# A change to a kernel

A Trainium2 kernel in Tile for eight cores. Each change is traced through the code before it is run; then its result is given, and at the end why.

## The inputs

From the reference program:

~~~python
D_MODEL = 1024
BATCH = 1
SEQ = 2048
DEPTH = 1
CHUNK = 64
D_MIX = D_MODEL
HEAD_DIM = 64
NORM_EPS = 1e-6
RWKV_WIDTH = D_MIX // 2
RWKV_HEADS = RWKV_WIDTH // HEAD_DIM
DECAY_LORA = 32
ICLR_LORA = 32
GATE_LORA = 96
RWKV_COLS = 3 * RWKV_WIDTH + DECAY_LORA + ICLR_LORA + GATE_LORA
GN_EPS = 64e-5
ATT_WIDTH = D_MIX - RWKV_WIDTH
ATT_Q_HEADS = ATT_WIDTH // HEAD_DIM
ATT_KV_HEADS = 2
ATT_GROUP = ATT_Q_HEADS // ATT_KV_HEADS
WINDOW = 128
WINDOW_CHUNKS = WINDOW // CHUNK
KEY_BAND = WINDOW_CHUNKS * CHUNK
ATT_COLS = (ATT_Q_HEADS + 2 * ATT_KV_HEADS) * HEAD_DIM
IN_COLS = RWKV_COLS + ATT_COLS
REL_BUCKETS = 32
REL_MAX_DIST = 128
NEG_INF = -1e30
N_GROUPS = 4
EXPERTS_PER_GROUP = 8
N_EXPERTS = N_GROUPS * EXPERTS_PER_GROUP
TOP_K = 2
D_EXPERT = D_MODEL // 2
ROW_BLOCK = 128
kernel_name = "hybrid_rwkv7_swa_sink_hmoe_block"
~~~

The reference program's inputs, by name, type and shape, before any split over the cores:

~~~text
x: bfloat16 [1, 2048, 1024]
c: bfloat16 [1, 1024]
ada_w: bfloat16 [1, 1024, 6144]
ada_b: bfloat16 [1, 6144]
norm1_g: bfloat16 [1, 1024]
w_in: bfloat16 [1, 1024, 2464]
rwkv_shift_mix: bfloat16 [1, 1696]
rwkv_w0: bfloat16 [1, 512]
rwkv_w2: bfloat16 [1, 32, 512]
rwkv_a0: bfloat16 [1, 512]
rwkv_a2: bfloat16 [1, 32, 512]
rwkv_g2: bfloat16 [1, 96, 512]
rwkv_k_k: bfloat16 [1, 512]
rwkv_k_a: bfloat16 [1, 512]
rwkv_r_k: bfloat16 [1, 8, 64]
rwkv_ln_w: bfloat16 [1, 512]
rwkv_ln_b: bfloat16 [1, 512]
q_norm_g: bfloat16 [1, 64]
k_norm_g: bfloat16 [1, 64]
attn_sinks: bfloat16 [1, 8]
rel_bias: bfloat16 [32, 8]
w_out: bfloat16 [1, 1024, 1024]
norm2_g: bfloat16 [1, 1024]
router_grp_w: bfloat16 [1, 1024, 4]
router_grp_b: bfloat16 [1, 4]
router_exp_w: bfloat16 [1, 1024, 32]
router_exp_b: bfloat16 [1, 32]
exp_w1: bfloat16 [1, 32, 1024, 512]
exp_w3: bfloat16 [1, 32, 1024, 512]
exp_w2: bfloat16 [1, 32, 512, 1024]
~~~

## The kernel

This version passes the check below. Parts that the changes do not touch are left out, as marked.

~~~python
import numpy as np
import ml_dtypes
import concourse.bass as bass
from concourse import mybir
from concourse.kernels.custom_comms.mesh import (
    tile_mesh_allgather_device,
    tile_mesh_alltoall_device,
)
F32, BF, I32, U32 = mybir.dt.float32, mybir.dt.bfloat16, mybir.dt.int32, mybir.dt.uint32
AF = mybir.ActivationFunctionType
OP = mybir.AluOpType
AX = mybir.AxisListType
GROUPS = [list(range(8))]
DBG = False
STOP = 99
LN20 = float(np.log(2.0**20))
C0 = float(0.5 * np.exp(-0.5))
NBLK = 39
NUNC = 16
NEG = -1e30
def input_shard_spec():
    ax = ("core_a", "core_b", "hbm")
    return {"ada_w": (None, None, ax), "ada_b": (None, ax)}
def _bucket(rel):
    half, exact = 16, 8
    b = np.where(rel > 0, half, 0)
    n = np.abs(rel)
    nf = np.maximum(n, 1).astype(np.float32)
    import math
    large = exact + (np.log(nf / np.float32(exact)) / np.float32(math.log(128 / exact)) * np.float32(half - exact)).astype(np.int32)
    large = np.minimum(large, half - 1)
    return b + np.where(n < exact, n, large)
def _consts():
    s = np.arange(128)[:, None]
    t = np.arange(128)[None, :]
    same = (s // 64) == (t // 64)
    strict = (same & (s < t)).astype(np.float32)
    incl = (same & (s <= t)).astype(np.float32)
# ... lines 39 to 47 left out
    iota = np.tile(np.arange(128)[None], (128, 1))
# ... lines 49 to 56 left out
def kernel(tc, ins, outs):
    nc = tc.nc
    PE, V, S, G = nc.tensor, nc.vector, nc.scalar, nc.gpsimd
    out = outs[0]
    pid = nc.partition_id()
    def T(pool, shape, dt, name, **kw):
        return pool.tile(list(shape), dt, name=name, tag=kw.pop("tag", name), **kw)
    def dump(name, ap, shape, dt):
        if DBG:
            d = nc.dram_tensor("dbg_" + name, list(shape), dt)
            nc.sync.dma_start(d[:], ap)
    cbf_np, cf_np, oh_np, flag_np = _consts()
    cbf_d = nc.inline_tensor(cbf_np, name="c_bf")
# ... lines 70 to 72 left out
    evc = [0]
    def evac(o, i):
        evc[0] += 1
        if evc[0] % 2:
            V.tensor_copy(o, i)
        else:
            S.copy(o, i)
    def mm(o, l, r, start, stop, **kw):
        PE.matmul(o, lhsT=l, rhs=r, start=start, stop=stop, **kw)
    from contextlib import ExitStack
    with ExitStack() as st:
        per = st.enter_context(tc.tile_pool(name="per", bufs=1))
        ap_ = st.enter_context(tc.tile_pool(name="ap", bufs=2, space=bass.MemoryType.PSUM))
        yps = [None]
        pps = [tc.alloc_tile_pool(name="pp", bufs=6, space=bass.MemoryType.PSUM)]
        def PS(name, dt=F32, alt=False, yb=False):
            if yb:
                return yps[0].tile([128, 512], dt, name=name, tag="yb")
            return (ap_ if alt else pps[0]).tile([128, 512 if dt == F32 else 1024], dt, name=name, tag="alt" if alt else "mm")
# ... lines 92 to 94 left out
        dumpc = T(per, [128, 1], F32, "dumpc")
        idb = cbf[:, 0:128]
        mask4 = cbf[:, 128:640]
        lvl = [cbf[:, 640 + 128 * i: 768 + 128 * i] for i in range(6)]
# ... lines 99 to 104 left out
        x_own = T(per, [128, 2, 1024], BF, "x_own")
        gt2r = T(per, [128, 1024], F32, "gt2r")
        wr = T(per, [128, 8, 36], BF, "wr")
        modT = T(per, [128, 48], F32, "modT")
# ... lines 109 to 111 left out
        tmp_pool = st.enter_context(tc.tile_pool(name="tmp", bufs=2))
        mix = tc.alloc_tile_pool(name="mix", bufs=1)
        stB = tc.alloc_tile_pool(name="stB", bufs=1, side="right")
        wkP = tc.alloc_tile_pool(name="wkP", bufs=1)
        stQ = tc.alloc_tile_pool(name="stQ", bufs=1)
        st1 = tc.alloc_tile_pool(name="st1", bufs=1)
# ... lines 118 to 123 left out
        flagc = T(stB, [128, 1], F32, "flagc")
        nc.sync.dma_start(prow0[0:8], ins["c"][0].rearrange("(k p) -> k p", p=128))
        S.dma_start(prow0[8:14], ins["ada_b"][0].rearrange("(k p) -> k p", p=128))
        nc.sync.dma_start(cbf[:], cbf_d[:])
        nc.sync.dma_start(x_own[:], xrow[bass.ds(pid * 256, 256), :].rearrange("(j p) d -> p j d", p=128))
        nc.sync.dma_start(x_h[:], xrow[bass.ds((pid * 256 + 1984) % 2048, 64), :])
        S.dma_start(prow0[14:22], ins["norm1_g"][0].rearrange("(k p) -> k p", p=128))
        S.dma_start(prow0[22:30], ins["norm2_g"][0].rearrange("(k p) -> k p", p=128))
        nc.sync.dma_start(ada[:, 0:4], adav[:, 0:4])
        nc.sync.dma_start(ada[:, 4:8], adav[:, 4:8])
        G.dma_start(cf[:], cf_d[:])
        G.dma_start(flagc[:], flag_d[bass.ds(pid, 1), :].rearrange("o p -> p o"))
        mhalf = T(per, [128, 3], F32, "mhalf")
        G.memset(mhalf[:], -0.5)
# ... lines 138 to 141 left out
        o = 12
        for n_, c_ in [("rwkv_w0", 4), ("rwkv_a0", 4), ("rwkv_k_k", 4), ("rwkv_k_a", 4)]:
            G.dma_start(prow1[o:o + c_], ins[n_][0].rearrange("(k p) -> k p", p=128))
            o += c_
        wv = ins["w_in"][0].rearrange("(k p) n -> p k n", p=128)
        for c_ in ((1024, 1696), (512, 1024)):
            nc.sync.dma_start(w_in[:, :, c_[0]:c_[1]], wv[:, :, c_[0]:c_[1]])
        W2A = T(stB, [64, 4, 2, 128], BF, "W2A")
        V.memset(W2A[:], 0.0)
        nc.sync.dma_start(W2A[0:32, :, 0, :], ins["rwkv_w2"][0].rearrange("l (i n) -> l i n", i=4))
        nc.sync.dma_start(W2A[32:64, :, 1, :], ins["rwkv_a2"][0].rearrange("l (i n) -> l i n", i=4))
        g2 = T(stB, [96, 512], BF, "g2")
        nc.sync.dma_start(g2[:], ins["rwkv_g2"][0])
        p0 = PS("p0", BF)
        PE.transpose(p0[:, 0:30], prow0[:], idb[0:30, 0:30])
        pc0 = T(stB, [128, 30], F32, "pc0")
        V.tensor_copy(pc0[:], p0[:, 0:30])
        sc_t = T(st1, [128, 8], F32, "sc_t")
        S.activation(sc_t[:], pc0[:, 0:8], AF.Tanh, scale=0.5)
        V.tensor_scalar(sc_t[:], sc_t[:], 0.5, 0.5, OP.mult, OP.add)
        V.tensor_mul(sc_t[:], sc_t[:], pc0[:, 0:8])
# ... lines 163 to 172 left out
        V.tensor_add(mloc[:], pav[:, :, 1], mloc[:])
        tile_mesh_allgather_device(tc, modT[:].rearrange("p (r f) -> p r f", r=8), mloc[:],
                                   "R p f -> S p R f", replica_groups=GROUPS)
        V.tensor_copy(w_in[:, 0, bass.ds(0, 2, step=1696)], modT[:, 0:2])
        for c_ in ((0, 512), (1696, 2464)):
            nc.sync.dma_start(w_in[:, :, c_[0]:c_[1]], wv[:, :, c_[0]:c_[1]])
        lnw = T(mix, [128, 512], BF, "lnw")
        lnb = T(mix, [128, 512], BF, "lnb")
# ... lines 181 to 183 left out
        rb = T(per, [128, 36], BF, "rb")
        nc.sync.dma_start(lnw[:], ins["rwkv_ln_w"][0:1].broadcast_to([128, 512]))
        nc.sync.dma_start(lnb[:], ins["rwkv_ln_b"][0:1].broadcast_to([128, 512]))
        nc.sync.dma_start(relb[:], ins["rel_bias"][:])
        nc.sync.dma_start(oh[:], oh_d[:])
        for hh in range(2):
            nc.sync.dma_start(sinkc[hh * 64:hh * 64 + 64, :],
                        ins["attn_sinks"][0].rearrange("(i a) -> a i", a=2)[hh:hh + 1].broadcast_to([64, 4]),
                        allow_slow_non_contiguous=True)
        nc.sync.dma_start(wr[:, :, 0:4], ins["router_grp_w"][0].rearrange("(k p) n -> p k n", p=128))
        nc.sync.dma_start(wr[:, :, 4:36], ins["router_exp_w"][0].rearrange("(k p) n -> p k n", p=128))
        nc.sync.dma_start(rb[:, 0:4], ins["router_grp_b"][0:1].broadcast_to([128, 4]))
        nc.sync.dma_start(rb[:, 4:36], ins["router_exp_b"][0:1].broadcast_to([128, 32]))
        zt = T(wkP, [128, 512], BF, "zt")
        G.memset(zt[:], 0.0)
        V.tensor_scalar(zt[:, 0:1], w_in[:, 7, 2463:2464], 0.0, None, OP.mult)
        dense = nc.dram_tensor("dense", [2176 * 1024], BF)
        dense_rows = dense[:].rearrange("(r d) -> r d", d=1024)
        nc.sync.dma_start(dense[:].rearrange("(p t d) -> p t d", p=128, d=512), zt[:].unsqueeze(1).broadcast_to([128, 34, 512]))
        ss = T(st1, [128, 3], F32, "ss")
        V.memset(ss[:], 1024.0)
# ... lines 205 to 229 left out
        for k in range(8):
            px = PS("px")
            sl = slice(k * 128, (k + 1) * 128)
            for q in range(2):
                mm(px[:, 0:64], x_h[:, sl], dg[0:64, 2, q, 0:64], q == 0, q == 1)
# ... lines 235 to 241 left out
        for k in range(8):
            V.tensor_scalar(hT[:, k, 0:64], xT[:, k, 0:64], G1f[:, k:k + 1], sh1f[:, k:k + 1], OP.mult, OP.add)
            if k % 2:
                V.tensor_scalar(hT[:, k, 64:320], xT[:, k, 64:320], G1[:, k:k + 1], modT[:, k:k + 1], OP.mult, OP.add)
            else:
                S.activation(hT[:, k, 64:320], xT[:, k, 64:320], AF.Identity, bias=modT[:, k:k + 1], scale=G1[:, k:k + 1])
        st1.release()
        st1 = tc.alloc_tile_pool(name="st1b", bufs=1, reuse_waits="tile")
        hTl = T(stB, [128, 8, 320], BF, "hTl")
# ... lines 251 to 256 left out
        p1 = PS("p1", BF)
        PE.transpose(p1[:, 0:64], prow1[:], idb[0:64, 0:64])
        pc = T(mix, [128, 36], F32, "pc")
        V.tensor_copy(pc[:], p1[:, 0:36])
# ... lines 261 to 273 left out
        V.memset(mh1[:], -0.5)
        def project(cols, tok, name):
            ps = PS(name)
            m = cols.stop - cols.start
            n = tok.stop - tok.start
            for k in range(8):
                mm(ps[0:m, 0:n], w_in[:, k, cols], hT[:, k, tok], k == 0, k == 7)
            return ps
        def shift(ps, m, col, o):
            t_ = tmp_pool.tile([128, 256], F32, name="sh", tag="sh")
            S.activation(t_[0:m], ps[0:m, 0:256], AF.Copy, scale=pc[0:m, col:col + 1])
            V.scalar_tensor_tensor(o, ps[0:m, 1:257], pomm[0:m, col:col + 1], t_[0:m], OP.mult, OP.add)
        lo = T(stB, [64, 256], BF, "lo")
        lof = T(stB, [64, 256], BF, "lof")
        ps = project(slice(1536, 1600), slice(63, 320), "plo")
# ... lines 289 to 292 left out
        ps = project(slice(1600, 1696), slice(63, 320), "pgl")
# ... lines 294 to 346 left out
        AR = T(wkP, [128, 4, 2, 2, 128], BF, "AR")
# ... lines 348 to 383 left out
        AKV = T(wkP, [128, 2, 8, 2, 64], BF, "AKV")
        Bk = T(wkP, [128, 2, 8, 64], BF, "Bk")
        Kk = T(wkP, [128, 2, 8, 64], BF, "Kk")
        Vt = T(wkP, [128, 2, 8, 64], BF, "Vt")
        def ttok(src, dst):
            ps = PS("ptt", BF)
            for j in range(2):
                for i in range(4):
                    PE.transpose(ps[:, (j * 4 + i) * 128:(j * 4 + i + 1) * 128], src(i, j), idb)
            pv = ps[:].rearrange("p (j h n) -> p j h n", j=2, h=8)
            for j in range(2):
                evac(dst(j), pv[:, j])
# ... lines 396 to 400 left out
        wk = tc.alloc_tile_pool(name="wk", bufs=1, reuse_waits="tile")
        X = T(wk, [128, 16, 4, 128], BF, "X")
# ... lines 403 to 420 left out
        TT = T(wk, [128, 16, 128], BF, "TT")
        P1 = T(wk, [128, 16, 128], BF, "P1")
        def b4(ap):
            return ap.unsqueeze(1).broadcast_to([128, 4, 128])
        for q in range(4):
# ... lines 426 to 432 left out
        for l in range(1, 6):
            bb = 2 ** l
            def half(ap, w):
                return ap.rearrange("p u (k w b) -> p (u k) w b", w=2, b=bb)[:, :, w, :]
            for q in range(4):
# ... lines 438 to 458 left out
        yp = tc.alloc_tile_pool(name="yp", bufs=1, space=bass.MemoryType.PSUM, reuse_waits="tile")
        pps[0] = tc.alloc_tile_pool(name="pp2", bufs=4, space=bass.MemoryType.PSUM, reuse_waits="tile")
        ps = PS("ptt", BF)
# ... lines 462 to 473 left out
        WU = T(wkP, [128, 2, 8, 2, 64], BF, "WU")
# ... lines 475 to 485 left out
        NM = T(mix, [128, 4, 4, 64], BF, "NM")
# ... lines 487 to 547 left out
        ps = PS("pva", alt=True)
# ... lines 549 to 554 left out
        for i2 in range(2):
            pn = PS("pnq", alt=True)
            mm(pn[:], bones, qsq[:, 2 * i2:2 * i2 + 2].rearrange("p a t -> p (a t)"), True, True)
            S.activation(qi[:, 2 * i2:2 * i2 + 2].rearrange("p a t -> p (a t)"), pn[:], AF.Ln, scale=1.0 / 64, bias=eps6[:])
        for g in range(2):
            pn = PS("pnk", alt=True)
            mm(pn[:, 0:320], bones, ksq[:, g], True, True)
            S.activation(ki[:, g], pn[:, 0:320], AF.Ln, scale=1.0 / 64, bias=eps6[:])
        S.activation(qi[:], qi[:], AF.Exp, scale=-0.5)
        S.activation(ki[:], ki[:], AF.Exp, scale=-0.5)
        qbd = T(stQ, [128, 16, 2, 64], F32, "qbd")
        G.memset(qbd[:], 0.0)
        khat = T(stQ, [128, 2, 320], F32, "khat")
        for hh in range(2):
            r_ = slice(hh * 64, hh * 64 + 64)
            G.tensor_tensor(qbd[r_, :, hh, :], qf[r_].rearrange("p i (c t) -> p (i c) t", c=4),
                            qi[r_].rearrange("p i (c t) -> p (i c) t", c=4), OP.mult)
        G.tensor_tensor(khat[:], kaf[:], ki[:], OP.mult)
        scr = nc.dram_tensor("relscr", [4, 128 * 191], BF)
        bsb = T(stQ, [128, 4, 191], BF, "bsb")
        for i in range(4):
# ... lines 576 to 579 left out
            evac(bsb[:, i], pr[:, 0:191])
        nc.sync.dma_start(scr[:].rearrange("i (p n) -> p i n", n=191), bsb[:])
        biast = T(stQ, [128, 2, 4, 128], BF, "biast")
        for hh in range(2):
            o_ = hh * 64 * 191 + 63
            nc.sync.dma_start(biast[hh * 64:hh * 64 + 64, 1],
                              scr[:, o_:o_ + 190 * 64].rearrange("i (q w) -> q i w", w=190)[:, :, 0:128])
        negm = T(mix, [128, 1], F32, "negm")
        V.tensor_scalar(negm[:], flagc[:], 1.0, -NEG, OP.subtract, OP.mult)
        V.tensor_copy(biast[:, 0], biast[:, 1])
        V.tensor_scalar(biast[:, 0, :, 0:64], biast[:, 1, :, 0:64], negm[:], None, OP.add)
        stB.release()
        p2 = tc.alloc_tile_pool(name="p2", bufs=1, side="right", reuse_waits="tile")
        at = tc.alloc_tile_pool(name="at", bufs=4, side="right", reuse_waits="tile")
        allm = T(p2, [128, 9, 768], BF, "allm")
        G.memset(allm[:, 0], 0.0)
        tile_mesh_allgather_device(tc, allm[:, 1:9], mine[:].rearrange("p i n -> p (i n)"),
                                   "R p f -> S p R f", replica_groups=GROUPS)
        yb = [yp.tile([128, 2, 4, 64], F32, name="yb%d" % p_, tag="yb%d" % p_) for p_ in range(2)]
        first = [True, True]
# ... lines 600 to 607 left out
        for j in range(2):
            ps = PS("prq")
            for h in range(8):
                i, p_ = h // 2, slice((h % 2) * 64, (h % 2) * 64 + 64)
                mm(ps[p_, i * 128:(i + 1) * 128], WU[:, j, h, 0], X[:, j * 8 + h, 1], True, True)
            V.tensor_add(RqT[:, :, j], ps[:].rearrange("p (i t) -> p i t", i=4), AR[:, :, j, 1])
# ... lines 614 to 640 left out
        for c in range(4):
# ... lines 642 to 645 left out
            lg = T(at, [128, 4, 128], F32, "lg")
            V.tensor_add(lg[:], ps[:].rearrange("p (i k) -> p i k", i=4), biast[:, 0 if c == 0 else 1])
            mx = T(at, [128, 4], F32, "mx")
            V.tensor_reduce(mx[:], lg[:], AX.X, OP.max)
# ... lines 650 to 656 left out
        for c in range(4):
# ... lines 658 to 665 left out
            for i in range(4):
                PE.transpose(pt[:, i * 128:(i + 1) * 128], pr_[:, i], idb)
            prT = T(at, [128, 4, 128], BF, "prT")
            S.copy(prT[:], pt[:, 0:512].rearrange("p (i q) -> p i q", i=4))
            po = PS("po", alt=True)
            for i in range(4):
                for hh in range(2):
                    mm(po[hh * 64:hh * 64 + 64, i * 64:(i + 1) * 64], Vb[:, c, (i // 2) * 64:(i // 2) * 64 + 64],
                       prT[:, i, hh * 64:hh * 64 + 64], True, True)
            S.copy(yT[:, 4:8, c * 64:(c + 1) * 64], po[:, 0:256].rearrange("p (i t) -> p i t", i=4))
        at.release()
        wk.release()
        stQ.release()
        wkP.release()
        w13p = tc.alloc_tile_pool(name="w13p", bufs=1, side="right", reuse_waits="tile")
        lt = tc.alloc_tile_pool(name="lt", bufs=1, reuse_waits="tile")
        w_out = T(lt, [128, 8, 1024], BF, "w_out")
        nc.sync.dma_start(w_out[:], ins["w_out"][0].rearrange("(k p) n -> p k n", p=128))
        w13 = T(w13p, [128, 8, 8, 2, 256], BF, "w13")
        V.tensor_copy(w13[:, :, 0, :, 0:1], allm[:, 8, 64:80].rearrange("p (m w) -> p m w", w=2).unsqueeze(3))
        pr4 = pid // 2
        hcol = (pid % 2) * 256
        for mh in range(2):
            for w_, nm in enumerate(("exp_w1", "exp_w3")):
                src = ins[nm][0].rearrange("(m f) d n -> f m d n", f=4)[bass.ds(pr4, 1), mh * 4:mh * 4 + 4, :, bass.ds(hcol, 256)]
                for m_ in range(4):
                    nc.sync.dma_start(w13[:, mh * 4 + m_, :, w_, :], src[:, m_].rearrange("o (k p) n -> p (o k) n", p=128))
        def rowb(dst, col):
            for h_ in range(2):
                pr = PS("prow")
                for k in range(4):
                    kk_ = h_ * 4 + k
                    PE.matmul(pr[:, k * 128:(k + 1) * 128], lhsT=col[:, kk_:kk_ + 1].broadcast_to([128, 128]),
                              rhs=idf, start=True, stop=True)
                evac(dst[:, h_ * 512:(h_ + 1) * 512], pr[:])
        gt1r = T(lt, [128, 1024], F32, "gt1r")
        G2r = T(lt, [128, 1024], F32, "G2r")
        sh2r = T(lt, [128, 1024], F32, "sh2r")
        x1 = T(p2, [128, 2, 1024], F32, "x1")
        rowb(gt1r, modT[:, 16:24])
        rowb(G2r, G2c)
        rowb(sh2r, modT[:, 24:32])
        rowb(gt2r, modT[:, 40:48])
        wrf = T(lt, [128, 8, 36], F32, "wrf")
        V.tensor_copy(wrf[:], wr[:])
# ... lines 711 to 716 left out
        for c in range(4):
            j, t_ = c // 2, slice((c % 2) * 64, (c % 2) * 64 + 64)
            for h in range(8):
                par, i = h % 2, h // 2
                p_ = slice(par * 64, par * 64 + 64)
                mm(yb[par][t_, j, i], RqT[p_, i, j, t_], Sl[p_, c, i * 64:(i + 1) * 64], False, True, skip_group_check=True)
        yc = T(lt, [128, 2, 4, 2, 64], F32, "yc")
# ... lines 724 to 744 left out
        for j in range(2):
            for i in range(4):
                PE.transpose(pt[:, (i * 2 + j) * 128:(i * 2 + j + 1) * 128], ytok[:, j, i * 128:(i + 1) * 128], idb)
        evac(yT[:, 0:4], pt[:].rearrange("p (i t) -> p i t", i=4))
        dump("yT", yT[:], [128, 8, 256], BF)
        for j in range(2):
            for n in range(2):
                ps = PS("pop")
                ns = slice(n * 512, (n + 1) * 512)
                for kx, k in enumerate((4, 5, 6, 7, 0, 1, 2, 3)):
                    mm(ps[:], yT[:, k, j * 128:(j + 1) * 128], w_out[:, k, ns], kx == 0, kx == 7)
                V.tensor_tensor(x1[:, j, ns], ps[:], gt1r[:, ns], OP.mult)
                G.tensor_tensor(x1[:, j, ns], x1[:, j, ns], x_own[:, j, ns], OP.add)
        dump("x1", x1[:], [128, 2, 1024], F32)
        x1T = T(lt, [128, 8, 256], F32, "x1T")
        for k in range(8):
            ps = PS("px1")
            for j in range(2):
                PE.transpose(ps[:, j * 128:(j + 1) * 128], x1[:, j, k * 128:(k + 1) * 128], idf)
            evac(x1T[:, k], ps[:, 0:256])
        ss2 = T(lt, [128, 2], F32, "ss2")
        rs2 = T(lt, [128, 2], F32, "rs2")
        junk2 = T(lt, [128, 1024], BF, "junk2", tag="ytok")
        for j in range(2):
            S.activation(junk2[:], x1[:, j], AF.Square, accum_out=ss2[:, j:j + 1])
        V.tensor_scalar(ss2[:], ss2[:], 1.0 / 1024, 1e-6, OP.mult, OP.add)
        G.tensor_tensor(rs2[:], ss2[:], mhalf[:, 0:2], OP.pow)
        h2b = T(p2, [128, 2, 1024], BF, "h2b")
        for j in range(2):
            xs = T(lt, [128, 1024], F32, "xs%d" % j)
            V.scalar_tensor_tensor(xs[:], x1[:, j], rs2[:, j:j + 1], G2r[:], OP.mult, OP.mult)
            (G if j else V).tensor_tensor(h2b[:, j], xs[:], sh2r[:], OP.add)
        lgt = T(lt, [128, 2, 40], F32, "lgt")
        V.memset(lgt[:], -3e38)
        ps = PS("prt")
        for j in range(2):
            for k in range(8):
                PE.matmul(ps[:, j * 36:(j + 1) * 36], lhsT=x1T[:, k, j * 128:(j + 1) * 128], rhs=wrg[:, k],
                          start=(k == 0), stop=(k == 7))
        Gt = T(p2, [128, 2, 32], F32, "Gt")
        for j in range(2):
            V.scalar_tensor_tensor(lgt[:, j, 0:4], ps[:, j * 36:j * 36 + 4], rs2[:, j:j + 1], rcst[:, 0:4], OP.mult, OP.add)
# ... lines 787 to 802 left out
        V.tensor_copy(gif[:], gi8[:, :, 0])
        V.tensor_tensor(goh[:], gif[:].unsqueeze(2).broadcast_to([128, 2, 4]),
                        iota[:, 0:4].unsqueeze(1).broadcast_to([128, 2, 4]), OP.is_equal)
        V.tensor_scalar(goh[:], goh[:], 1.0, -NEG, OP.subtract, OP.mult)
        for j in range(2):
            V.tensor_tensor(lgt[:, j, 8:40].rearrange("p (g e) -> p g e", g=4), lgt[:, j, 8:40].rearrange("p (g e) -> p g e", g=4),
                            goh[:, j].unsqueeze(2).broadcast_to([128, 4, 8]), OP.add)
            V.max(e8[:, j], lgt[:, j, 8:40])
            V.max_index(ei8[:, j], e8[:, j], lgt[:, j, 8:40])
        V.tensor_copy(eif[:], ei8[:, :, 0:2])
        V.tensor_tensor(ge_[:], lgt[:, :, 0:4], g8[:, :, 0:1].broadcast_to([128, 2, 4]), OP.subtract)
        S.activation(ge_[:], ge_[:], AF.Exp)
        V.tensor_reduce(gs[:], ge_[:], AX.X, OP.add)
        V.reciprocal(gs[:], gs[:])
        V.tensor_sub(ed[:], e8[:, :, 1], e8[:, :, 0])
        S.activation(ed[:], ed[:], AF.Exp)
        V.tensor_scalar(ww[:, :, 0], ed[:], 1.0, None, OP.add)
        V.reciprocal(ww[:, :, 0], ww[:, :, 0])
        V.tensor_mul(ww[:, :, 0], ww[:, :, 0], gs[:])
        V.tensor_mul(ww[:, :, 1], ww[:, :, 0], ed[:])
        for j in range(2):
            V.tensor_scalar(Gt[:, j], iota[:, 0:32], eif[:, j, 0:1], ww[:, j, 0:1], OP.is_equal, OP.mult)
            V.tensor_scalar(oh2[:, j], iota[:, 0:32], eif[:, j, 1:2], ww[:, j, 1:2], OP.is_equal, OP.mult)
            V.tensor_add(Gt[:, j], Gt[:, j], oh2[:, j])
        V.scalar_tensor_tensor(h2b[:, 0, 0:1], Gt[:, 0, 0:1], 0.0, h2b[:, 0, 0:1], OP.mult, OP.add)
        dump("Gt", Gt[:], [128, 2, 32], F32)
        dump("h2b", h2b[:], [128, 2, 1024], BF)
        gall = T(p2, [128, 16, 32], F32, "gall")
        tile_mesh_allgather_device(tc, gall[:].rearrange("p (r j) e -> p r (j e)", r=8),
                                   Gt[:].rearrange("p j e -> p (j e)"), "R p f -> S p R f", replica_groups=GROUPS, stream="gate")
        h2d = nc.dram_tensor("h2d", [128, 16 * 1024], BF)
        h2d_rows = h2d[:].rearrange("p (t d) -> (p t) d", t=16)
        tile_mesh_allgather_device(tc, h2d[:].rearrange("p (r f) -> p r f", r=8),
                                   h2b[:].rearrange("p j d -> p (j d)"), "R p f -> S p R f", replica_groups=GROUPS)
        lt.release()
        mix.release()
        w2p = tc.alloc_tile_pool(name="w2p", bufs=1, side="right", reuse_waits="tile")
        w2s = T(w2p, [128, 8, 2, 1024], BF, "w2s")
        src = ins["exp_w2"][0].rearrange("(m f) d n -> f m d n", f=4)[bass.ds(pr4, 1), :, bass.ds(hcol, 256), :]
        for m_ in range(8):
            nc.sync.dma_start(w2s[:, m_], src[:, m_].rearrange("o (k p) n -> p (o k) n", p=128))
        mo = tc.alloc_tile_pool(name="mo", bufs=1, reuse_waits="tile")
        cmask = T(mo, [128, 8, 16], F32, "cmask")
        G.memset(cmask[:], 1.0)
        G.memset(cmask[:, :, 0:1], 0.0)
        thr = T(mo, [128, 16], F32, "thr")
        V.tensor_scalar(thr[:], iota[:, 0:16], 128.0, None, OP.mult)
        gsel = T(mo, [128, 16, 8], F32, "gsel")
        V.tensor_copy(gsel[:], gall[:, :, bass.ds(pidv // 2, 8, step=4)])
        hm = T(mo, [128, 16, 8], BF, "hm")
        V.tensor_scalar(hm[:], gsel[:], 0.0, None, OP.is_gt)
        psx = PS("pcnt")
        hmf = hm[:].rearrange("p t m -> p (t m)")
        mm(psx[:, 128:256], aones, hmf, True, True)
        mm(psx[:, 0:128], triu, hmf, True, True)
        tot = T(mo, [128, 8, 16], F32, "tot")
        cum = T(mo, [128, 8, 16], F32, "cum")
        V.tensor_copy(tot[:], psx[:, 128:256].rearrange("p (t m) -> p m t", m=8))
        V.tensor_tensor_scan(cum[:].rearrange("p m t -> p (m t)"), cmask[:].rearrange("p m t -> p (m t)"),
                             tot[:].rearrange("p m t -> p (m t)"), 0.0, OP.mult, OP.add)
        cmp_ = T(mo, [128, 8, 16], F32, "cmp_")
# ... lines 864 to 875 left out
        V.tensor_tensor(cum[:], cum[:], base[:].unsqueeze(2).broadcast_to([128, 8, 16]), OP.add)
        slot = T(mo, [128, 16, 8], F32, "slot")
        V.tensor_tensor(slot[:], psx[:, 0:128].rearrange("p (t m) -> p t m", m=8), cum[:].rearrange("p m t -> p t m"), OP.add)
        V.tensor_mul(slot[:], slot[:], hm[:])
        sl1 = T(mo, [128, 16, 2], F32, "sl1")
        V.tensor_reduce(sl1[:], slot[:].rearrange("p t (g s) -> p t s g", s=2), AX.X, OP.add)
        sli = T(mo, [128, 32], I32, "sli")
        bli = T(mo, [128, 32], I32, "bli")
        blk = T(mo, [128, 32], F32, "blk")
        pos = T(mo, [128, 32], F32, "pos")
        V.tensor_copy(sli[:], sl1[:].rearrange("p t s -> p (t s)"))
        V.tensor_single_scalar(bli[:], sli[:], 7, OP.logical_shift_right)
        V.tensor_copy(blk[:], bli[:])
        V.scalar_tensor_tensor(pos[:], blk[:], -128.0, sl1[:].rearrange("p t s -> p (t s)"), OP.mult, OP.add)
        vals = T(mo, [128, 16, 2, 4], BF, "vals")
        hit = T(mo, [128, 16, 2], F32, "hit")
        wgt = T(mo, [128, 16, 2], F32, "wgt")
        V.tensor_reduce(hit[:], hm[:].rearrange("p t (g s) -> p t s g", s=2), AX.X, OP.max)
        V.tensor_reduce(wgt[:], gsel[:].rearrange("p t (g s) -> p t s g", s=2), AX.X, OP.add)
        V.tensor_copy(vals[:, :, :, 2], wgt[:])
        V.tensor_sub(vals[:, :, :, 3], wgt[:], vals[:, :, :, 2])
        V.tensor_scalar(vals[:, :, :, 0], hit[:], cf[:, 320:321], None, OP.mult)
        V.tensor_add(vals[:, :, :, 0], vals[:, :, :, 0], hit[:])
        V.tensor_mul(vals[:, :, :, 1], hit[:], iota[:, 0:16].unsqueeze(2).broadcast_to([128, 16, 2]))
        boh = T(mo, [128, 32, NBLK], BF, "boh")
        V.tensor_tensor(boh[:], iota[:, 0:NBLK].unsqueeze(1).broadcast_to([128, 32, NBLK]),
                        blk[:].unsqueeze(2).broadcast_to([128, 32, NBLK]), OP.is_equal)
        rv = T(mo, [128, 32, 4, NBLK], BF, "rv")
        vf_ = vals[:].rearrange("p t s q -> p (t s) q")
        poh = T(mo, [128, 32, 128], BF, "poh")
        for q in range(4):
            (V if q < 2 else G).tensor_tensor(rv[:, :, q], boh[:], vf_[:, :, q:q + 1].broadcast_to([128, 32, NBLK]), OP.mult)
        psl = PS("pslots")
        for t in range(32):
            V.tensor_scalar(poh[:, t], iotab[:], pos[:, t:t + 1], None, OP.is_equal)
            mm(psl[:, 0:4 * NBLK], poh[:, t], rv[:, t].rearrange("p a b -> p (a b)"), t == 0, t == 31)
        regf = T(mo, [128, NBLK, 7], F32, "regf")
        regg = T(mo, [128, NBLK], F32, "regg")
        regs = T(mo, [128, NBLK + 1], I32, "regs")
        V.tensor_tensor(regf[:], iota[:, 0:NBLK].unsqueeze(2).broadcast_to([128, NBLK, 7]),
                        cnb[:, 0:7].unsqueeze(1).broadcast_to([128, NBLK, 7]), OP.is_ge)
        V.tensor_reduce(regg[:], regf[:], AX.X, OP.add)
        V.tensor_copy(regs[:, 1:NBLK + 1], regg[:])
        V.tensor_copy(regs[:, 0:1], cnb[:, 7:8])
        lst = T(mo, [128, 4, NBLK], F32, "lst")
        V.tensor_copy(lst[:], psl[:, 0:4 * NBLK].rearrange("p (a b) -> p a b", a=4))
        ig = T(mo, [128, NBLK], I32, "ig")
        isc = T(mo, [128, NBLK], I32, "isc")
        emp = T(mo, [128, NBLK], F32, "emp")
        igf = T(mo, [128, NBLK], F32, "igf")
        iof = T(mo, [128, NBLK], F32, "iof")
        rw = T(mo, [128, NBLK], F32, "rw")
        V.tensor_scalar(emp[:], lst[:, 0], 0.5, None, OP.is_lt)
        V.scalar_tensor_tensor(igf[:], lst[:, 0], 16.0, lst[:, 1], OP.mult, OP.add)
        V.tensor_scalar(igf[:], igf[:], -16.0, None, OP.add)
        V.scalar_tensor_tensor(igf[:], emp[:], 16.0, igf[:], OP.mult, OP.add)
        V.tensor_copy(ig[:], igf[:])
        V.tensor_scalar(iof[:], emp[:], dumpc[:], None, OP.mult)
        V.tensor_add(iof[:], iof[:], igf[:])
        V.tensor_copy(isc[:], iof[:])
        V.tensor_add(rw[:], lst[:, 2], lst[:, 3])
        dump("ig", ig[:], [128, NBLK], I32)
        dump("isc", isc[:], [128, NBLK], I32)
        dump("rw", rw[:], [128, NBLK], F32)
        dump("regs", regs[:], [128, NBLK + 1], I32)
        pps[0].release()
        yp.release()
        yps[0] = tc.alloc_tile_pool(name="ydn", bufs=2, space=bass.MemoryType.PSUM, reuse_waits="tile")
        pps[0] = tc.alloc_tile_pool(name="pp3", bufs=4, space=bass.MemoryType.PSUM, reuse_waits="tile")
        mb = tc.alloc_tile_pool(name="mb", bufs=2, reuse_waits="tile")
        nb = nc.values_load(regs[0:1, 0:1], min_val=0, max_val=NBLK)
        w13f = w13[:].rearrange("p m k w n -> p (m k w n)")
        w2f = w2s[:].rearrange("p m k n -> p (m k n)")
        bst = {}
        def gather(b):
            X_ = T(mb, [128, 1024], BF, "X_", bufs=4)
            G.indirect_dma_start(X_[:], None, h2d_rows, bass.IndirectOffsetOnAxis(ap=ig[:, b:b + 1], axis=0),
                                 bounds_check=2047, oob_is_err=False)
            bst[b] = [X_]
        def up(b):
            X_ = bst[b][0]
            ev = nc.tensor.value_load(regs[0:1, 1 + b:2 + b], min_val=0, max_val=7)
            pt = PS("pxt", BF, alt=True)
            for k in range(8):
                PE.transpose(pt[:, k * 128:(k + 1) * 128], X_[:, k * 128:(k + 1) * 128], idb)
            XT = T(mb, [128, 8, 128], BF, "XT")
            V.tensor_copy(XT[:, 0:4], pt[:, 0:512].rearrange("p (k t) -> p k t", k=4))
            S.copy(XT[:, 4:8], pt[:, 512:1024].rearrange("p (k t) -> p k t", k=4))
            pu = PS("pu")
            for k in range(8):
                mm(pu[:], XT[:, k], w13f[:, bass.ds(ev * 4096 + k * 512, 512)], k == 0, k == 7)
            su = T(mb, [128, 256], F32, "su")
            S.activation(su[:], pu[:, 0:256], AF.Silu)
            hd = T(mb, [128, 256], BF, "hd")
            V.tensor_mul(hd[:], pu[:, 256:512], su[:])
            bst[b] = [ev, hd]
        def down(b):
            ev, hd = bst[b]
            pt2 = PS("pht", BF)
            for k in range(2):
                PE.transpose(pt2[:, k * 128:(k + 1) * 128], hd[:, k * 128:(k + 1) * 128], idb)
            HT = T(mb, [128, 2, 128], BF, "HT")
            V.tensor_copy(HT[:], pt2[:, 0:256].rearrange("p (k t) -> p k t", k=2))
            Y_ = T(mb, [128, 1024], BF, "Y_", bufs=4)
            for n in range(2):
                pd = PS("pd", yb=True)
                for k in range(2):
                    mm(pd[:], HT[:, k], w2f[:, bass.ds(ev * 2048 + k * 1024 + n * 512, 512)], k == 0, k == 1)
                if n:
                    V.tensor_scalar(Y_[:, 512:1024], pd[:], rw[:, b:b + 1], None, OP.mult)
                else:
                    S.activation(Y_[:, 0:512], pd[:], AF.Copy, scale=rw[:, b:b + 1])
            G.indirect_dma_start(dense_rows, bass.IndirectOffsetOnAxis(ap=isc[:, b:b + 1], axis=0), Y_[:], None,
                                 bounds_check=2175, compute_op=OP.add)
        def run(bs):
            for b in bs[:3]:
                gather(b)
            up(bs[0])
            for n_, b in enumerate(bs):
                if n_ + 3 < len(bs):
                    gather(bs[n_ + 3])
                if n_ + 1 < len(bs):
                    up(bs[n_ + 1])
                down(b)
        run(list(range(NUNC)))
        def rest(groups):
            if groups:
                with tc.If(nb > groups[0][0]):
                    run(groups[0])
                    rest(groups[1:])
        gs_ = [2, 3, 4, 6, 8]
        b0, groups = NUNC, []
        for g_ in gs_:
            groups.append(list(range(b0, b0 + g_)))
            b0 += g_
        assert b0 == NBLK
        rest(groups)
        mb.release()
        mo.release()
        w2p.release()
        w13p.release()
        fin = tc.alloc_tile_pool(name="fin", bufs=1, reuse_waits="tile")
        dview = dense[0:2048 * 1024].rearrange("(p s j f) -> p s j f", p=128, s=8, j=2)
        oview = out[0].rearrange("(r j p) d -> p r j d", j=2, p=128)
        for j in range(2):
            rcv = T(fin, [128, 8, 1024], BF, "rcv%d" % j)
            tile_mesh_alltoall_device(tc, rcv[:], dview[:, :, j, :], "R p S f -> S p R f", replica_groups=GROUPS)
            ob = T(fin, [128, 1024], BF, "ob%d" % j)
            of = T(fin, [128, 1024], F32, "of%d" % j)
            for n in range(2):
                ns = slice(n * 512, (n + 1) * 512)
                ps = PS("pfin")
                for r in range(8):
                    mm(ps[:], idb, rcv[:, r, ns], r == 0, r == 7)
                V.tensor_mul(of[:, ns], ps[:], gt2r[:, ns])
                V.tensor_add(ob[:, ns], of[:, ns], x1[:, j, ns])
            oall = T(fin, [128, 8, 1024], BF, "oall%d" % j)
            tile_mesh_allgather_device(tc, oall[:], ob[:], "R p f -> S p R f", replica_groups=GROUPS)
            (nc.sync if j else S).dma_start(oview[:, :, j, :], oall[:])
        fin.release()
        p2.release()
        pps[0].release()
        yps[0].release()
~~~

## The check

Each version is built for the chip and then run in the instruction-level simulator with its race detector on. The run must end, and the outputs must be finite and agree with the reference within bounds. A version can fail by a data race, a semaphore race, a deadlock, NaN or inf, wrong values, a read of memory that it has not written, or a refusal by the build. The simulator fills memory that was never written with NaN and refuses most reads of bytes that still belong to an earlier tile. Tile gives a tile its slot at its first write; tiles of one tag take their slots in the order in which the code first writes them, while other ready work may be reordered; a deadlock over slots is found when the kernel is built.

## Change 1, to the kernel above

~~~diff
--- before.py
+++ after.py
@@ -2,6 +2,7 @@
 import ml_dtypes
 import concourse.bass as bass
 from concourse import mybir
+from concourse.replica_groups import get_cc_xor_peer_info
 from concourse.kernels.custom_comms.mesh import (
     tile_mesh_allgather_device,
     tile_mesh_alltoall_device,
@@ -11,6 +12,7 @@
 OP = mybir.AluOpType
 AX = mybir.AxisListType
 GROUPS = [list(range(8))]
+POOL_SP = [mybir.EngineType.Pool, mybir.EngineType.SP]
 DBG = False
 STOP = 99
 LN20 = float(np.log(2.0**20))
@@ -824,19 +826,19 @@
             V.tensor_scalar(Gt[:, j], iota[:, 0:32], eif[:, j, 0:1], ww[:, j, 0:1], OP.is_equal, OP.mult)
             V.tensor_scalar(oh2[:, j], iota[:, 0:32], eif[:, j, 1:2], ww[:, j, 1:2], OP.is_equal, OP.mult)
             V.tensor_add(Gt[:, j], Gt[:, j], oh2[:, j])
-        V.scalar_tensor_tensor(h2b[:, 0, 0:1], Gt[:, 0, 0:1], 0.0, h2b[:, 0, 0:1], OP.mult, OP.add)
         dump("Gt", Gt[:], [128, 2, 32], F32)
         dump("h2b", h2b[:], [128, 2, 1024], BF)
         gall = T(p2, [128, 16, 32], F32, "gall")
         tile_mesh_allgather_device(tc, gall[:].rearrange("p (r j) e -> p r (j e)", r=8),
                                    Gt[:].rearrange("p j e -> p (j e)"), "R p f -> S p R f", replica_groups=GROUPS, stream="gate")
+        V.scalar_tensor_tensor(h2b[:, 0, 0:1], gall[:, 0, 0:1], 0.0, h2b[:, 0, 0:1], OP.mult, OP.add)
         h2d = nc.dram_tensor("h2d", [128, 16 * 1024], BF)
         h2d_rows = h2d[:].rearrange("p (t d) -> (p t) d", t=16)
         tile_mesh_allgather_device(tc, h2d[:].rearrange("p (r f) -> p r f", r=8),
                                    h2b[:].rearrange("p j d -> p (j d)"), "R p f -> S p R f", replica_groups=GROUPS)
         lt.release()
         mix.release()
-        w2p = tc.alloc_tile_pool(name="w2p", bufs=1, side="right", reuse_waits="tile")
+        w2p = tc.alloc_tile_pool(name="w2p", bufs=1, reuse_waits="tile")
         w2s = T(w2p, [128, 8, 2, 1024], BF, "w2s")
         src = ins["exp_w2"][0].rearrange("(m f) d n -> f m d n", f=4)[bass.ds(pr4, 1), :, bass.ds(hcol, 256), :]
         for m_ in range(8):
@@ -897,19 +899,20 @@
         V.tensor_scalar(vals[:, :, :, 0], hit[:], cf[:, 320:321], None, OP.mult)
         V.tensor_add(vals[:, :, :, 0], vals[:, :, :, 0], hit[:])
         V.tensor_mul(vals[:, :, :, 1], hit[:], iota[:, 0:16].unsqueeze(2).broadcast_to([128, 16, 2]))
-        boh = T(mo, [128, 32, NBLK], BF, "boh")
+        mt = tc.alloc_tile_pool(name="mt", bufs=1, reuse_waits="tile")
+        boh = T(mt, [128, 32, NBLK], BF, "boh")
         V.tensor_tensor(boh[:], iota[:, 0:NBLK].unsqueeze(1).broadcast_to([128, 32, NBLK]),
                         blk[:].unsqueeze(2).broadcast_to([128, 32, NBLK]), OP.is_equal)
-        rv = T(mo, [128, 32, 4, NBLK], BF, "rv")
+        rv = T(mt, [128, 32, 4, NBLK], BF, "rv")
         vf_ = vals[:].rearrange("p t s q -> p (t s) q")
-        poh = T(mo, [128, 32, 128], BF, "poh")
+        poh = T(mt, [128, 32, 128], BF, "poh")
         for q in range(4):
             (V if q < 2 else G).tensor_tensor(rv[:, :, q], boh[:], vf_[:, :, q:q + 1].broadcast_to([128, 32, NBLK]), OP.mult)
         psl = PS("pslots")
         for t in range(32):
             V.tensor_scalar(poh[:, t], iotab[:], pos[:, t:t + 1], None, OP.is_equal)
             mm(psl[:, 0:4 * NBLK], poh[:, t], rv[:, t].rearrange("p a b -> p (a b)"), t == 0, t == 31)
-        regf = T(mo, [128, NBLK, 7], F32, "regf")
+        regf = T(mt, [128, NBLK, 7], F32, "regf")
         regg = T(mo, [128, NBLK], F32, "regg")
         regs = T(mo, [128, NBLK + 1], I32, "regs")
         V.tensor_tensor(regf[:], iota[:, 0:NBLK].unsqueeze(2).broadcast_to([128, NBLK, 7]),
@@ -942,13 +945,14 @@
         yp.release()
         yps[0] = tc.alloc_tile_pool(name="ydn", bufs=2, space=bass.MemoryType.PSUM, reuse_waits="tile")
         pps[0] = tc.alloc_tile_pool(name="pp3", bufs=4, space=bass.MemoryType.PSUM, reuse_waits="tile")
+        mt.release()
         mb = tc.alloc_tile_pool(name="mb", bufs=2, reuse_waits="tile")
         nb = nc.values_load(regs[0:1, 0:1], min_val=0, max_val=NBLK)
         w13f = w13[:].rearrange("p m k w n -> p (m k w n)")
         w2f = w2s[:].rearrange("p m k n -> p (m k n)")
         bst = {}
-        def gather(b):
-            X_ = T(mb, [128, 1024], BF, "X_", bufs=4)
+        def gather(b, tag="X_"):
+            X_ = T(mb, [128, 1024], BF, "X_", tag=tag, bufs=4 if tag == "X_" else 2)
             G.indirect_dma_start(X_[:], None, h2d_rows, bass.IndirectOffsetOnAxis(ap=ig[:, b:b + 1], axis=0),
                                  bounds_check=2047, oob_is_err=False)
             bst[b] = [X_]
@@ -975,63 +979,82 @@
             for k in range(2):
                 PE.transpose(pt2[:, k * 128:(k + 1) * 128], hd[:, k * 128:(k + 1) * 128], idb)
             HT = T(mb, [128, 2, 128], BF, "HT")
-            V.tensor_copy(HT[:], pt2[:, 0:256].rearrange("p (k t) -> p k t", k=2))
+            S.copy(HT[:], pt2[:, 0:256].rearrange("p (k t) -> p k t", k=2))
             Y_ = T(mb, [128, 1024], BF, "Y_", bufs=4)
             for n in range(2):
+                ns = slice(n * 512, (n + 1) * 512)
                 pd = PS("pd", yb=True)
                 for k in range(2):
                     mm(pd[:], HT[:, k], w2f[:, bass.ds(ev * 2048 + k * 1024 + n * 512, 512)], k == 0, k == 1)
-                if n:
-                    V.tensor_scalar(Y_[:, 512:1024], pd[:], rw[:, b:b + 1], None, OP.mult)
-                else:
-                    S.activation(Y_[:, 0:512], pd[:], AF.Copy, scale=rw[:, b:b + 1])
+                V.scalar_tensor_tensor(Y_[:, ns], pd[:], rw[:, b:b + 1], gt2r[:, ns], OP.mult, OP.mult)
             G.indirect_dma_start(dense_rows, bass.IndirectOffsetOnAxis(ap=isc[:, b:b + 1], axis=0), Y_[:], None,
                                  bounds_check=2175, compute_op=OP.add)
-        def run(bs):
-            for b in bs[:3]:
-                gather(b)
+        def run(bs, after):
+            bs_ = bs + after
             up(bs[0])
             for n_, b in enumerate(bs):
-                if n_ + 3 < len(bs):
-                    gather(bs[n_ + 3])
+                if n_ + 3 < len(bs_) and bs_[n_ + 3] not in bst:
+                    gather(bs_[n_ + 3], "Xn%d" % after[0] if bs_[n_ + 3] in after else "X_")
                 if n_ + 1 < len(bs):
                     up(bs[n_ + 1])
                 down(b)
-        run(list(range(NUNC)))
-        def rest(groups):
-            if groups:
-                with tc.If(nb > groups[0][0]):
-                    run(groups[0])
-                    rest(groups[1:])
         gs_ = [2, 3, 4, 6, 8]
         b0, groups = NUNC, []
         for g_ in gs_:
             groups.append(list(range(b0, b0 + g_)))
             b0 += g_
         assert b0 == NBLK
+        for b in range(3):
+            gather(b)
+        run(list(range(NUNC)), groups[0][:2])
+        def rest(groups):
+            if groups:
+                with tc.If(nb > groups[0][0]):
+                    after = groups[1][:2] if len(groups) > 1 else []
+                    if len(groups[0]) > 2:
+                        gather(groups[0][2])
+                    else:
+                        gather(after[0], "Xn%d" % after[0])
+                    run(groups[0], after)
+                    rest(groups[1:])
         rest(groups)
         mb.release()
         mo.release()
         w2p.release()
         w13p.release()
-        fin = tc.alloc_tile_pool(name="fin", bufs=1, reuse_waits="tile")
+        fin = tc.alloc_tile_pool(name="fin", bufs=1, side="right", reuse_waits="tile")
         dview = dense[0:2048 * 1024].rearrange("(p s j f) -> p s j f", p=128, s=8, j=2)
         oview = out[0].rearrange("(r j p) d -> p r j d", j=2, p=128)
-        for j in range(2):
-            rcv = T(fin, [128, 8, 1024], BF, "rcv%d" % j)
-            tile_mesh_alltoall_device(tc, rcv[:], dview[:, :, j, :], "R p S f -> S p R f", replica_groups=GROUPS)
-            ob = T(fin, [128, 1024], BF, "ob%d" % j)
-            of = T(fin, [128, 1024], F32, "of%d" % j)
+        rcv = [T(fin, [128, 8, 1024], BF, "rcv%d" % j) for j in range(2)]
+        ob = [T(fin, [128, 1024], BF, "ob%d" % j) for j in range(2)]
+        gath = [T(fin, [128, 7, 1024], BF, "gath%d" % j) for j in range(2)]
+        with tc.collective(replica_groups=GROUPS, shared_outs=[r_[:] for r_ in rcv], sems=2) as cc:
+            inc = [cc.remote_dma_broadcast_einops(rcv[j][:], dview[:, :, j, :], remote_sem=cc.sems[j],
+                                                  rearrange="R p S f -> S p R f") for j in range(2)]
+            for j in range(2):
+                cc.wait_inc(cc.sems[j], inc[j], acquire=[rcv[j][:]])
+        for j in range(2):
             for n in range(2):
                 ns = slice(n * 512, (n + 1) * 512)
                 ps = PS("pfin")
                 for r in range(8):
-                    mm(ps[:], idb, rcv[:, r, ns], r == 0, r == 7)
-                V.tensor_mul(of[:, ns], ps[:], gt2r[:, ns])
-                V.tensor_add(ob[:, ns], of[:, ns], x1[:, j, ns])
-            oall = T(fin, [128, 8, 1024], BF, "oall%d" % j)
-            tile_mesh_allgather_device(tc, oall[:], ob[:], "R p f -> S p R f", replica_groups=GROUPS)
-            (nc.sync if j else S).dma_start(oview[:, :, j, :], oall[:])
+                    mm(ps[:], idb, rcv[j][:, r, ns], r == 0, r == 7)
+                V.tensor_add(ob[j][:, ns], ps[:], x1[:, j, ns])
+            with tc.collective(replica_groups=GROUPS, shared_outs=[gath[j][:]], sems=1, stream="out",
+                               alternate_barrier_sems=True) as cc:
+                (got,) = cc.sems
+                for arm in tc.SwitchCoreId(POOL_SP, n=128):
+                    r = arm.logical % 8
+                    if r:
+                        peer = get_cc_xor_peer_info(arm.logical, r)
+                        cc.remote_dma(gath[j][:, r - 1], ob[j][:], remote_sem=got, pid=peer.peer_pid,
+                                      routing_id=peer.peer_routing_id, dma_engine_mask=peer.peer_dma_mask)
+                    else:
+                        cc.wait_entry_barrier(synchronizes=[])
+                        n_ = sum(bin(get_cc_xor_peer_info(arm.logical + q, q).peer_dma_mask).count("1") for q in range(1, 8))
+                        cc.wait_inc(got, n_, acquire=[gath[j][:]])
+                        nc.sync.dma_start(oview[:, 0, j, :], ob[j][:])
+                        nc.sync.dma_start(oview[:, 1:8, j, :], gath[j][:])
         fin.release()
         p2.release()
         pps[0].release()
~~~

### Trace

1. Hunks in order.
   - An import and `POOL_SP` are added.
   - The `h2b` tie now reads `gall[:, 0, 0:1]` and sits after the gate allgather.
   - `w2p` goes from the right side to the left.
   - `boh`, `rv`, `poh`, `regf` move from `mo` to a new pool `mt`, released before `mb`.
   - `gather` takes a tag; new tags `Xn16/18/21/25/31` have 2 slots each.
   - In `down`, `HT` is copied on ScalarE, and both `Y_` halves are written by VectorE with `gt2r` multiplied in.
   - `run` and `rest` prefetch across groups.
   - `fin` goes right, with `rcv`, `ob`, `gath`; one collective with two semaphores does the all-to-all.
   - The output allgather becomes sends to one core, inside `SwitchCoreId`.

2. The `h2b` tie. Who writes `gall` first? `tile_mesh_allgather_device(tc, gall...)` stands just above. It sends `Gt`, which no longer depends on this tie, so there is no circle: `Gt`, gate gather, tie, `h2d` gather. The value is a finite gate times 0.0 plus `h2b`, which leaves `h2b` unchanged.

3. Pool order. On the left, `lt` and `mix` are released, then `w2p`, `mo`, `mt` open; `mt` closes, `mb` opens; then `mb`, `mo`, `w2p` close. On the right lie `p2`, `w13p`; `w13p` closes, `fin` opens and closes, then `p2`. Both sides close last in, first out. `regg`, `regs` and `lst` enter `mo` while `mt` is open; each has its own name and its bytes are written before reads.

4. Does `w2s` on former `lt` and `mix` bytes stall for ever? Its loads must wait for readers of the old tiles. Those finish with router work and `h2b`; none needs `w2s`. `h2b`, `Gt` and `gall` are in `p2`, outside those bytes. `reuse_waits="tile"` supplies the waits, so no circle forms.

5. Space. Old `mo` extras: `boh` 2496, `rv` 9984, `poh` 8192, `regf` 1092, total 21764 bytes. Old `mb`: `X_` 8192, `XT` 4096, `su` 2048, `hd` 1024, `HT` 1024, `Y_` 8192, total 24576. New `mb` adds five tags of 4096, giving 45056, and overlays `mt`. Old sum 46340, new peak 45056; moving `w2s` changes sides, not the total. `fin`: `rcv` 32768, `ob` 4096, `gath` 28672, total 65536, exactly the size of `w13` (8·8·2·256·2), and on its side.

6. `mb` over `mt`: could a gather into `X_` overwrite `rv` or `poh` while the slot matmuls read them? `ig` itself comes from `lst`, copied from `psl` after t = 31. The offsets of every gather therefore follow all those matmuls. `regf` is read by `regg`'s reduction; the reuse wait covers it.

7. Gather trips. Before `run`, blocks 0, 1, 2. In the first run with `after` = [16, 17], n_ = 0 gathers 3, n_ = 12 gathers 15, n_ = 13 gathers 16 and n_ = 14 gathers 17, both under `Xn16`, filling its two slots; n_ = 15 gives index 18, not below 18.
   - Group [16, 17]: 18 is gathered first, then index 3 = 19 at n_ = 0, both `Xn18`.
   - Group [18, 19, 20]: 20 first, 21 and 22 under `Xn21`.
   - Group [21..24]: 23 first, then 24, 25, 26.
   - Group [25..30]: 27, 28, 29, 30, then 31, 32 under `Xn31`.
   - Last: 33, then 34 to 38; `after` is empty, and its conditional never indexes `after[0]`.
   Each block is gathered once before its `up`, and no extra tag asks for a third slot.

8. `X_` slots: four. At n_ = 1 block 4 takes the slot of block 0, whose `up(0)` came earlier in code. Later ones follow the same three-ahead distance, so no slot waits on a reader written after its own need.

9. If nb is 16, are prefetched rows legal? For an empty block `emp` is 1, so `igf` = 0 − 16 + 16 = 0: row 0, in bounds. The tile goes unread. If nb is 17, the gathers of 18 and 19 are likewise unread; their accumulating stores never run.

10. `down`. `V.scalar_tensor_tensor(Y_[:, ns], pd[:], rw[:, b:b + 1], gt2r[:, ns], ...)` has one PSUM tensor, one SBUF tensor and a `[P,1]` scalar; the Trainium skill's PSUM page allows at most one PSUM tensor input on VectorE. `gt2r` is in `per`, filled by `rowb(gt2r, modT[:, 40:48])` long before. Multiplying each expert term by a column factor before the sum equals multiplying the sum; the later `of` multiply is gone, so the factor enters once. Rounding moves but stays bf16 scale. ScalarE may read PSUM for `HT`.

11. Collective one. `rcv[j]` and `dview[:, :, j, :]` keep the old shapes and pattern. Each j has its own semaphore and its own `inc[j]`, so one transfer cannot fill the other's count. `shared_outs` names both `rcv` tiles, whose `w13` bytes must be free before peers write; `wait_inc(..., acquire=[rcv[j][:]])` precedes the matmuls.

12. Collective two. Core r in 1..7 sends `ob[j]` to logical xor r, which is the core with low bits 0, at slot r − 1: seven disjoint slots. The receiver sums mask bits over `logical + q` with q = 1..7, the same masks the senders use, and waits for all before reading `gath`. Slot q − 1 lands at `oview[:, q, j, :]` and the receiver's own `ob` at 0: the row order of `x_own` if logical equals `pid` modulo 8. Two trips use separate `gath` tiles, and `alternate_barrier_sems=True` separates their barriers; the receiver calls `wait_entry_barrier` since it sends nothing.

13. Only the core with r = 0 now writes `out`; formerly every core wrote it whole. If the check read every core's copy, seven would be unwritten. The printed lines do not state which copy is read; the new code is consistently built around one writer, so this stays an open risk.

14. Weighing: pools, tags, slots, operands and counts close. The riskiest new access is the read of `gath[j]` for the store, closed by `cc.wait_inc(got, n_, acquire=[gath[j][:]])`. The single writer of `out` and the unseen internals of the collective builder are what remain. The forecast is a pass.

Verdict before the run: it passes the check (chance of passing: 69 in 100).

### Result

The version passed the check.

## Why change 1 passed

A near version deadlocked:

~~~text
concourse.bass_interp.DeadlockException: Deadlock detected!
Tile X__3519 (needed by I-3518, BassTileConditionalBlock from kernel.py::1012) is waiting for a slot of tag 'X_' (without tag= or offset=, a tile's tag is its name) of pool 'mb' (bufs=4); all of that tag's slots are held by X__3280, X__3335, X__3408, X__3446.
If the tiles on a line above must be live at the same time, raise bufs= for their tag or give some of them another tag.
Core 0, ins I-5696, BassTileRelease from test.py::544 deadlocked waiting for instruction I-3536, InstMatmult from kernel.py::964 to complete in instruction I-5696
[cut]
~~~

From that version to this one:

~~~diff
--- before.py
+++ after.py
@@ -952,6 +952,6 @@
         w2f = w2s[:].rearrange("p m k n -> p (m k n)")
         bst = {}
-        def gather(b):
-            X_ = T(mb, [128, 1024], BF, "X_", bufs=4)
+        def gather(b, tag="X_"):
+            X_ = T(mb, [128, 1024], BF, "X_", tag=tag, bufs=4 if tag == "X_" else 2)
             G.indirect_dma_start(X_[:], None, h2d_rows, bass.IndirectOffsetOnAxis(ap=ig[:, b:b + 1], axis=0),
                                  bounds_check=2047, oob_is_err=False)
@@ -995,5 +995,5 @@
             for n_, b in enumerate(bs):
                 if n_ + 3 < len(bs_) and bs_[n_ + 3] not in bst:
-                    gather(bs_[n_ + 3])
+                    gather(bs_[n_ + 3], "Xn%d" % after[0] if bs_[n_ + 3] in after else "X_")
                 if n_ + 1 < len(bs):
                     up(bs[n_ + 1])
@@ -1012,5 +1012,8 @@
                 with tc.If(nb > groups[0][0]):
                     after = groups[1][:2] if len(groups) > 1 else []
-                    gather((groups[0] + after)[2])
+                    if len(groups[0]) > 2:
+                        gather(groups[0][2])
+                    else:
+                        gather(after[0], "Xn%d" % after[0])
                     run(groups[0], after)
                     rest(groups[1:])
~~~

The place most likely to break is the `X_` slots across the nested `tc.If` blocks. A tile gathered before a block and read inside it keeps its slot until that block ends, because Tile schedules an `If` as one unit.

The near version gave every gather tag `X_`, with four slots. Recounted: 16 and 17 are gathered before the first `If` and read in it. 18 and 19 are gathered in it and read in the second `If`, nested inside the first. All four slots are then held when `gather(20)` asks for a fifth.

The message says `X__3519`, needed by conditional block I-3518, waits while `X__3280`, `X__3335`, `X__3408` and `X__3446` hold the tag. These are likely blocks 20 and 16 to 19; the message does not give block numbers.

In the passing version `"Xn%d" % after[0] if bs_[n_ + 3] in after else "X_"` and `gather(after[0], "Xn%d" % after[0])` give the two tiles that cross each boundary their own two-slot tag. `X_` then serves only tiles gathered and read in the same stretch, so its slots recycle. The slot shortage comes from the message; the unit rule comes from Tile's description of `If`, and the holding until the block ends is inferred from both.

On a chip. No chip run of this version is shown, and a pass in the simulator leaves that open.

The trace in hindsight. The forecast was right. Step 7 decided it: its walk puts two tiles under each `Xn` tag and finds that "no extra tag asks for a third slot", and the recount agrees for 16/17, 18/19, 21/22, 25/26 and 31/32. Step 2 is wrong in one phrase: `Gt` did not depend on the tie before either, since the old tie only read `Gt` and wrote `h2b`; its finding that there is no circle stands. Step 8 is thin: three-ahead distance alone does not free slots held across an `If`, and the trace never says why the extra tags are needed. Step 14 ranks the `gath` read as riskiest instead. Steps 12 and 13 rest partly on unseen builder and checker behaviour; the pass settles for this check that a single writer of `out` is accepted.

To carry over. When a prefetch is moved ahead of nested `tc.If` blocks, count per tag the tiles gathered outside a block and read inside it as held until that block ends, and check that the inner blocks still find all the free slots they need; one free slot may not be enough.
